# A change to a kernel

A Trainium2 kernel in raw Bass for eight cores. Each change is traced through the code before it is run; then its result is given, and at the end why.

## The inputs

From the reference program:

~~~python
D_MODEL = 1024
BATCH = 16
SEQ = 2048
DEPTH = 1
HEAD_DIM = 64
ATTN_GROUPS = ((128, 1), (512, 4), (2048, 16))
ATTN_WIDTH = 3 * D_MODEL // 4
N_ATTN_HEADS = ATTN_WIDTH // HEAD_DIM
HEADS_PER_GROUP = N_ATTN_HEADS // len(ATTN_GROUPS)
ATTN_OUT_WIDTH = HEADS_PER_GROUP * HEAD_DIM
FOURIER_WIDTH = D_MODEL // 4
FOURIER_GROUPS = 4
FOURIER_GROUP_DIM = FOURIER_WIDTH // FOURIER_GROUPS
ROPE_THETA = 500000.0
ROPE_DIM = HEAD_DIM // 4
MEM_LEN = 256
CROSS_HEADS = 4
CROSS_HEAD_DIM = D_MODEL // CROSS_HEADS
D_FF = 4 * D_MODEL
QUERY_BLOCK = 64
EPS = 1e-6
IN_WIDTH = FOURIER_WIDTH + 3 * ATTN_WIDTH + 2 * D_MODEL
NEG_BIG = -1e30
kernel_name = 'hybrid_fourier_dilated_encoder_block'
def setup_inputs(seed: int = 0) -> dict:
    key = jax.random.key(seed)
    ks = jax.random.split(key, 20)
    f32 = jnp.float32
    def nrm(k, shape, fan_in):
        return jax.random.normal(k, shape, f32) * (fan_in ** -0.5)
    def gain(k, shape):
        return 1.0 + 0.01 * jax.random.normal(k, shape, f32)
    return {
        'x': jax.random.normal(ks[0], (BATCH, SEQ, D_MODEL), f32),
        'mem': jax.random.normal(ks[1], (BATCH, MEM_LEN, D_MODEL), f32),
        'norm_mix': gain(ks[2], (DEPTH, D_MODEL)),
        'w_in': nrm(ks[3], (DEPTH, D_MODEL, IN_WIDTH), D_MODEL),
        'fourier_mix': nrm(ks[4], (DEPTH, FOURIER_GROUPS, FOURIER_GROUP_DIM, FOURIER_GROUP_DIM), FOURIER_GROUP_DIM),
        'w_fourier_branch': nrm(ks[5], (DEPTH, FOURIER_WIDTH, D_MODEL), FOURIER_WIDTH),
        'w_attn_branch': nrm(ks[6], (DEPTH, ATTN_OUT_WIDTH, D_MODEL), ATTN_OUT_WIDTH),
        'w_mix_out': nrm(ks[7], (DEPTH, D_MODEL, D_MODEL), D_MODEL),
        'norm_cross': gain(ks[8], (DEPTH, D_MODEL)),
        'norm_mem': gain(ks[9], (DEPTH, D_MODEL)),
        'w_cq': nrm(ks[10], (DEPTH, D_MODEL, D_MODEL), D_MODEL),
        'w_ckv': nrm(ks[11], (DEPTH, D_MODEL, 2 * D_MODEL), D_MODEL),
        'w_co': nrm(ks[12], (DEPTH, D_MODEL, D_MODEL), D_MODEL),
        'norm_mlp': gain(ks[13], (DEPTH, D_MODEL)),
        'w_up': nrm(ks[14], (DEPTH, D_MODEL, D_FF), D_MODEL),
        'w_down': nrm(ks[15], (DEPTH, D_FF, D_MODEL), D_FF),
        'norm_final': gain(ks[16], (D_MODEL,)),
    }
~~~

## The kernel

This version passes the check below. Parts that the changes do not touch are left out, as marked.

~~~python
import contextlib
import numpy as np
import ml_dtypes
import concourse.bass as bass
import concourse.mybir as mybir
from concourse.bass_utils import run_bass_kernel_spmd
F32 = mybir.dt.float32
BF16 = mybir.dt.bfloat16
AF = mybir.ActivationFunctionType
ALU = mybir.AluOpType
S = 2048
D = 1024
NT = 16
# ... lines 14 to 16 left out
class Edge:
    def __init__(self, name, sem, values):
        self.name = name
        self.sem = sem
        self.values = values.setdefault(name, {})
        self.n = 0
    def one(self, key):
        self.n += 1
        self.values[key] = self.n
        return 1
    def dma(self, key):
        self.n += 16
        self.values[key] = self.n
        return 16
    def at(self, key):
        return self.values.get(key, 1)
# ... lines 33 to 36 left out
    def wait_ge(self, sem, value):
        if self.past.get(sem.num, 0) < value:
            self.past[sem.num] = value
            self.e.wait_ge(sem, value)
# ... lines 41 to 46 left out
        before = self.ends[b]
# ... lines 48 to 50 left out
    def ring(self, edge, key, lo=0):
# ... lines 52 to 65 left out
        before = self.ends.get(self.order[i - self.n], self.none) if i >= self.n else self.none
# ... lines 67 to 71 left out
def host_constants():
# ... lines 73 to 77 left out
    for p in range(128):
# ... lines 79 to 81 left out
        elif e < 16:
# ... lines 83 to 118 left out
    for p in range(128):
# ... lines 120 to 122 left out
        elif e < 16:
# ... lines 124 to 157 left out
def key_tiles_of(g):
# ... lines 159 to 162 left out
    def run(a):
        r, j = divmod(a, L)
# ... lines 165 to 177 left out
def emit(nseq, values):
    nc = bass.Bass("TRN2", target_bir_lowering=False)
    dr = {}
    dr['x'] = nc.dram_tensor("x", [nseq, S, D], F32, kind="ExternalInput").ap()
    dr['mem'] = nc.dram_tensor("mem", [nseq, 256, D], F32, kind="ExternalInput").ap()
    for name, shp in W_SPECS:
        dr[name] = nc.dram_tensor(name, shp, F32, kind="ExternalInput").ap()
    for name, shp, dt in CONST_SPECS:
        dr[name] = nc.dram_tensor(name, shp, dt, kind="ExternalInput").ap()
    out_d = nc.dram_tensor("out", [nseq, S, D], F32, kind="ExternalOutput").ap()
    sizes = [('const', 2816), ('memnT', 2048), ('wring', NSLOT * 4096), ('hT', 8 * 2048), ('temps', 4096),
             ('yfT', 2 * 2048), ('ya', 4 * 2048), ('X', 16 * 1024 * 2), ('U', 15360)]
    off, total = {}, 0
    for name, n in sizes:
        off[name] = total
        total += n
    with contextlib.ExitStack() as es:
# ... lines 195 to 197 left out
        def edge(name):
            if name not in edges:
                edges[name] = Edge(name, es.enter_context(nc.semaphore(name)), values)
            return edges[name]
        def view(at, size, dt=BF16, pat=None, **kw):
            v = A[:, at:at + size]
            if dt == F32:
                v = v.bitcast(F32)
            return v.rearrange(pat, **kw) if pat else v
        def psf(b):
            return PSt[:, b, :]
        c0 = off['const']
# ... lines 210 to 218 left out
        ST = view(c0 + 1920, 384, F32)
# ... lines 220 to 222 left out
        memnT = view(off['memnT'], 2048, pat="p (c m) -> p c m", c=8)
        wslots = [view(off['wring'] + i * 4096, 4096, pat="p (a b) -> p a b", a=8) for i in range(NSLOT)]
        hT = view(off['hT'], 8 * 2048, pat="p (c t) -> p c t", c=8)
        xn = [view(off['temps'] + i * 1024, 1024) for i in range(4)]
        yfT = view(off['yfT'], 2 * 2048, pat="p (c t) -> p c t", c=2)
        yaT = view(off['ya'], 4096, pat="p (c t) -> p c t", c=2)
        ropec = view(off['ya'], 2048)
        ropes = view(off['ya'] + 2048, 2048)
        rt = [view(off['ya'] + 4096 + i * 1024, 1024, F32) for i in range(4)]
        KT = view(off['ya'] + 4096, 2048, pat="p (c m) -> p c m", c=8)
        VT = view(off['ya'] + 6144, 2048, pat="p (c m) -> p c m", c=8)
        PT = [view(off['temps'] + i * 1024, 1024, pat="p (h q) -> p h q", h=2) for i in range(2)]
        qb = [[view(o + i * 512, 512) for i in range(2)] for o in (off['X'] + 29504, off['temps'] + 2048)]
        mask1 = view(off['temps'] + 3072, 512)
        rden = [view(off['temps'] + 2048 + i * 1024, 1024, F32) for i in range(2)]
        X0, U0 = off['X'], off['U']
        xres = view(X0, 16 * 2048, F32, pat="p (n d) -> p n d", n=16)
        xin = [[view(o + i * 2048, 2048, F32) for i in range(4)] for o in (X0 + 8192, off['ya'])]
        memst = [view(off['yfT'] + i * 2048, 2048, F32) for i in range(2)]
# ... lines 242 to 257 left out
        mask0 = view(X0 + 31360, 1024)
        merged = [view(o, 4096, pat="p (c t) -> p c t", c=8) for o in (X0 + 16384, X0 + 20480, X0 + 24576, U0 + 4096)]
        gt = [view(U0 + i * 1024, 1024, F32) for i in range(4)]
        wfb = view(X0 + 28672, 2048, pat="p (k j) -> p k j", k=2)
        wab = view(X0 + 30720, 2048, pat="p (k j) -> p k j", k=2)
        KW = [view(o, 4096, pat="p (c m) -> p c m", c=4) for o in (off['ya'], U0 + 11264)]
        VW = [view(o, 4096, pat="p (h j) -> p h j", h=4) for o in (off['yfT'], U0)]
        PTc = [view(o, 4096, pat="p (n t) -> p n t", n=8) for o in (off['ya'] + 4096, U0 + 4096)]
        rdc = [view(U0 + 8192 + i * 1024, 1024, F32) for i in range(2)]
# ... lines 267 to 272 stand in the diff
        none = (never, None)
        values.setdefault('never', {})[None] = 0
        const_in = [edge('const_in%d' % i) for i in range(14)]
        x_in = [edge('x_in%d' % i) for i in range(4)]
        mem_in = [edge('mem_in%d' % i) for i in range(2)]
        w_in = [edge('w_in%d' % i) for i in range(NSLOT)]
        dft_in = [edge('dft_in%d' % i) for i in range(3)]
        rope_in = [edge('rope_in%d' % i) for i in range(2)]
        mask_in = [edge('mask_in%d' % i) for i in range(2)]
        wfb_in, wab_in, gfin_in = edge('wfb_in'), edge('wab_in'), edge('gfin_in')
        xr_in = [edge('xr_in%d' % i) for i in range(NT)]
        out_sent = [edge('out_sent%d' % i) for i in range(2)]
        setup_done = edge('setup_done')
# ... lines 286 to 291 stand in the diff
        dft_read, sin_put, yf_put = edge('dft_read'), edge('sin_put'), edge('yf_put')
        qk_mm, qb_put, perm_mm = edge('qk_mm'), edge('qb_put'), edge('perm_mm')
        cos_put, sinr_put, qk_put = edge('cos_put'), edge('sinr_put'), edge('qk_put')
        pads_put, v_mm, v_put = edge('pads_put'), edge('v_mm'), edge('v_put')
        s_mm, p_exp, o_mm = edge('s_mm'), edge('p_exp'), edge('o_mm')
        p_mask = {'dve': edge('p_mask_dve'), 'pool': edge('p_mask_pool')}
        o_put = [edge('o_put_act'), edge('o_put_dve'), edge('o_put_dve')]
        den_ln, den_put, ya_put = edge('den_ln'), edge('den_put'), edge('ya_put')
        gate_mm = [edge('gate_mm%d' % i) for i in range(4)]
        tanh_put, branch_put, merged_put = edge('tanh_put'), edge('branch_put'), edge('merged_put')
        mix_mm, x1_put = edge('mix_mm'), edge('x1_put')
        k_mm, k_put, vt_mm, vt_put = edge('k_mm'), edge('k_put'), edge('vt_mm'), edge('vt_put')
# ... lines 304 to 310 left out
        pe, act, dve, pool, sp = Queue(nc.tensor), Queue(nc.scalar), Queue(nc.vector), Queue(nc.gpsimd), Queue(nc.sync)
# ... lines 312 to 316 left out
            return wp.slot.get(key, 0)
        def weights_of(g, n):
            return PT[ALL_STEPS.index((g, n)) % 2]
        def step_before(g, n, k=1):
            i = ALL_STEPS.index((g, n)) - k
            return ALL_STEPS[i] if i >= 0 else None
        def masker(g, n):
            return 'pool' if g == 2 or g == 1 and n % 2 == 1 else 'dve'
        def norm_index(s, which, t):
# ... lines 326 to 331 stand in the diff
            if g == 0:
                return 'qk'[n // 2 % 2], n % 2, n // 4
            return 'qk'[n // 8], n // 4 % 2, n % 4
        def cast_of(s, g, n):
            return qb[0 if s == 0 and g == 0 else 1][n % 2]
        def pe_turn(s, which, t):
            n = norm_index(s, which, t)
            b, (e, k) = ps.ring(hT_put, n)
            pe.wait_ge(e.sem, e.at(k))
            pe.wait_ge(const_in[0].sem, const_in[0].at(0))
            pe.wait_ge(xn_put.sem, xn_put.at(n))
            pb = psf(b).bitcast(BF16)
            for dc in range(8):
                i = pe.e.transpose(pb[:, dc * 128:(dc + 1) * 128], xn[n % 4][:, dc * 128:(dc + 1) * 128], ident)
            i.then_inc(turned.sem, turned.one(n))
# ... lines 347 to 356 left out
        def pe_u(s, tg):
            i = slot((s, 'u'))
            pe.wait_ge(w_in[i].sem, w_in[i].at((s, 'u')))
            pe.wait_ge(hT_put.sem, hT_put.at(norm_index(s, 'x', tg * 4 + 3)))
            for j in range(2):
                b, (e, k) = ps.ring(u_put, (s, tg, j))
                pe.wait_ge(e.sem, e.at(k))
                for dc in range(8):
                    m = mm(psf(b), wslots[i][:, dc, j * 128:(j + 1) * 128], hT[:, dc, tg * 512:(tg + 1) * 512], dc == 0, dc == 7)
# ... lines 366 to 400 left out
        def pe_project(s, g, n, lo):
# ... lines 402 to 406 left out
            for dc in range(8):
                m = mm(psf(b), wslots[i][:, dc, c * 128:(c + 1) * 128], hT[:, dc, tg * 512:(tg + 1) * 512], dc == 0, dc == 7)
# ... lines 409 to 416 left out
        def pe_values(s, g, t, lo):
# ... lines 418 to 422 left out
            for dc in range(8):
                for r, (at, step, count) in enumerate(runs):
                    out = PSt[r * 64:r * 64 + count, b, 0:256]
                    m = mm(out, hT[:, dc, bass.ds(at, count, step=step)], wslots[i][:, dc, 0:256], dc == 0, dc == 7, len(runs) > 1)
            m.then_inc(v_mm.sem, v_mm.one((s, g, t)))
            wp.end((s, 'v', g), v_mm, (s, g, t))
        def pe_first_group(s):
            if s == 0:
                for t in range(4):
                    pe_turn(s, 'x', t)
            for tg in range(NTG):
                pe_u(s, tg)
                for i in range(4):
# ... lines 436 to 439 left out
                    if s == 0 and tg < 3:
                        pe_turn(s, 'x', n + 4)
            for t in range(16):
# ... lines 443 to 447 left out
                if s == 0 and t in (12, 13):
                    pe_turn(s, 'mem', t - 12)
# ... lines 450 to 482 left out
        def pe_attend(s, g):
            for n in range(len(STEPS[g])):
# ... lines 485 to 488 left out
                elif n < 4:
# ... lines 490 to 497 left out
                elif n < 4:
# ... lines 499 to 501 left out
        def pe_memory_key(s, fc):
# ... lines 503 to 507 left out
            for dc in range(8):
                m = mm(psf(b)[:, 0:256], wslots[i][:, dc, (fc % 4) * 128:(fc % 4 + 1) * 128], memnT[:, dc, :], dc == 0, dc == 7)
            m.then_inc(k_mm.sem, k_mm.one((s, fc)))
            wp.end(key, k_mm, (s, fc))
        def pe_memory_value(s, fc):
# ... lines 513 to 517 left out
            for dc in range(8):
                m = mm(psf(b)[:, 0:256], wslots[i][:, dc, (fc % 4) * 128:(fc % 4 + 1) * 128], memnT[:, dc, :], dc == 0, dc == 7)
            m.then_inc(vt_mm.sem, vt_mm.one((s, fc)))
            wp.end(key, vt_mm, (s, fc))
# ... lines 522 to 547 left out
        def pe_gates(s):
# ... lines 549 to 552 left out
            for half in range(2):
                for tg in range(NTG):
                    cols = slice(tg * 512, (tg + 1) * 512)
                    for mc in range(half * 4, half * 4 + 4):
                        part = slice((mc % 4) * 128, (mc % 4 + 1) * 128)
                        for which, name in enumerate('fa'):
# ... lines 559 to 561 left out
                            b, (e, k) = ps.ring(tanh_put, (s, tg, mc, which), 6 if (tg, mc) == (0, 0) else 0)
                            pe.wait_ge(e.sem, e.at(k))
                            for dc in range(8):
                                m = mm(psf(b), wslots[i][:, dc, part], hT[:, dc, cols], dc == 0, dc == 7)
                            m.then_inc(gate_mm[which].sem, gate_mm[which].one((s, tg, mc)))
                            wp.end(key, gate_mm[which], (s, tg, mc))
                            if (tg, mc, which) == (0, 0, 0):
# ... lines 569 to 573 left out
                        m.then_inc(gate_mm[2].sem, gate_mm[2].one((s, tg, mc)))
# ... lines 575 to 579 left out
                        m.then_inc(gate_mm[3].sem, gate_mm[3].one((s, tg, mc)))
        def pe_mix(s, tg):
            pe.wait_ge(merged_put.sem, merged_put.at((s, tg, 7)))
            for tt in range(4):
                for nh in range(2):
                    key = (s, 'mix', nh)
                    i = slot(key)
                    pe.wait_ge(w_in[i].sem, w_in[i].at(key))
                    b, (e, k) = ps.ring(x1_put, (s, tg, tt, nh))
                    pe.wait_ge(e.sem, e.at(k))
                    for fc in range(8):
                        m = mm(psf(b), merged[tg][:, fc, tt * 128:(tt + 1) * 128], wslots[i][:, fc, :], fc == 0, fc == 7)
                    m.then_inc(mix_mm.sem, mix_mm.one((s, tg, tt, nh)))
                    wp.end(key, mix_mm, (s, tg, tt, nh))
                for n in range(2):
                    if tg < 2:
# ... lines 596 to 606 stand in the diff
                    b, (e, k) = ps.ring(cp_put, (s, tg, h, mt))
                    pe.wait_ge(e.sem, e.at(k))
                    for dc in range(8):
                        at = h * 256 + mt * 128
                        m = mm(psf(b), KW[dc // 4][:, dc % 4, at:at + 128], hT[:, dc, cols], dc == 0, dc == 7)
                    m.then_inc(cs_mm.sem, cs_mm.one((s, tg, h, mt)))
                if h > 0:
                    pe_cross_sums(s, tg, h - 1)
        def pe_cross_sums(s, tg, h):
            b, (e, k) = ps.ring(cd_ln, (s, tg, h))
            pe.wait_ge(e.sem, e.at(k))
            pe.wait_ge(cp_put.sem, cp_put.at((s, tg, h, 1)))
            pe.wait_ge(const_in[1].sem, const_in[1].at(0))
            for mt in range(2):
                m = mm(psf(b), ones, PTc[tg % 2][:, 2 * h + mt, :], mt == 0, mt == 1)
            m.then_inc(cd_mm.sem, cd_mm.one((s, tg, h)))
        def pe_cross_out(s, tg):
            pe.wait_ge(vw_put.sem, vw_put.at((s, 15)))
            pe.wait_ge(pn_put.sem, pn_put.at((s, tg, 3)))
            for tt in range(4):
                for nh in range(2):
                    b, (e, k) = ps.ring(x2_put, (s, tg, tt, nh))
                    pe.wait_ge(e.sem, e.at(k))
                    for n in range(8):
                        m = mm(psf(b), PTc[tg % 2][:, n, tt * 128:(tt + 1) * 128], VW[n % 2][:, n // 2, nh * 512:(nh + 1) * 512], n == 0, n == 7)
# ... lines 632 to 653 stand in the diff
                    pe.wait_ge(w_in[i].sem, w_in[i].at(key))
                    b, (e, k) = ps.ring(relu_put, (s, p, tg, fc))
                    pe.wait_ge(e.sem, e.at(k))
                    for dc in range(8):
                        m = mm(psf(b), wslots[i][:, dc, (fc % 4) * 128:(fc % 4 + 1) * 128], hT[:, dc, tg * 512:(tg + 1) * 512], dc == 0, dc == 7)
                    m.then_inc(up_mm.sem, up_mm.one((s, p, tg, fc)))
                    if tg == 3:
                        wp.end(key, up_mm, (s, p, tg, fc))
            def down(p, tg):
                pe.wait_ge(a2_put.sem, a2_put.at((s, p, tg, 7)))
                for tt in range(4):
# ... lines 665 to 669 left out
                        pe.wait_ge(e.sem, e.at(k))
                        for fc in range(8):
                            m = mm(psf(b), a2T[tg % 2][:, fc, tt * 128:(tt + 1) * 128], wslots[i][:, fc, :], fc == 0, fc == 7)
                        m.then_inc(down_mm.sem, down_mm.one((s, p, tg, tt, nh)))
                        if tg == 3 and tt == 3:
                            wp.end(key, down_mm, (s, p, tg, tt, nh))
                    if p == 3 and s + 1 < nseq:
                        pe_turn(s + 1, 'x', tg * 4 + tt)
                        if tg == 3 and tt >= 2:
# ... lines 679 to 687 stand in the diff
                    down(p, tg)
        def pe_program():
            for s in range(nseq):
                pe_first_group(s)
                for g in range(3):
                    pe_attend(s, g)
                pe_gates(s)
                for tg in range(NTG):
                    pe_mix(s, tg)
                pe_cross(s)
                pe_mlp(s)
        def staged_free(queue, s, t):
            k = out_sent[t % 2].values
            queue.wait_ge(out_sent[t % 2].sem, k.get((s, t - 2), k.get((s - 1, t + 14), 0)))
        def act_mean(n, xt, out):
            c = stat_column(n)
            act.e.activation(out=out, in_=xt, func=AF.Square, accum_out=ST[:, c:c + 1]).then_inc(squared.sem, squared.one(n))
# ... lines 705 to 712 stand in the diff
            act.wait_ge(x_in[t % 4].sem, x_in[t % 4].at((s, t)))
            act_stats(norm_index(s, 'x', t), xin[min(s, 1)][t % 4])
        def act_stats_mem(s, t):
            act.wait_ge(mem_in[t].sem, mem_in[t].at(s))
            act_stats(norm_index(s, 'mem', t), memst[t])
        def act_stats_final(s, t):
            act.wait_ge(x3_put.sem, x3_put.at((s, 3, t // 4, t % 4, 1)))
            act_mean(norm_index(s, 'fin', t), xres[:, t, :], junk)
        def act_u(s, tg):
# ... lines 722 to 777 left out
        def act_memory(s, n):
# ... lines 779 to 782 left out
            else:
                act.wait_ge(vt_mm.sem, vt_mm.at((s, n - 8)))
# ... lines 785 to 812 left out
        def act_gates(s):
            act_inverse(s, 0)
            for n, (tg, mc) in enumerate(GATE_BLOCKS):
                for which in range(2):
                    act.wait_ge(gate_mm[which].sem, gate_mm[which].at((s, tg, mc)))
                    if n > 0:
                        act.wait_ge(branch_put.sem, branch_put.at((s, *GATE_BLOCKS[n - 1], which)))
                    act.e.activation(out=gt[which], in_=psf(ps.of(tanh_put, (s, tg, mc, which))), func=AF.Tanh, scale=0.5).then_inc(tanh_put.sem, tanh_put.one((s, tg, mc, which)))
                if mc == 1 and tg < 3:
                    act_inverse(s, tg + 1)
        def act_stats_of(s, which, tg, put, last):
            for tt in range(4):
                act.wait_ge(put.sem, put.at(last(tt)))
                act_stats(norm_index(s, which, tg * 4 + tt), xres[:, tg * 4 + tt, :])
        def act_mix(s, tg):
            for tt in range(4):
# ... lines 829 to 840 left out
                        act.e.activation(out=VW[mt][:, h, half * 512:(half + 1) * 512], in_=psf(ps.of(vw_put, (s, n))), func=AF.Copy).then_inc(vw_put.sem, vw_put.one((s, n)))
                act.wait_ge(x1_put.sem, x1_put.at((s, tg, tt, 1)))
                act_stats(norm_index(s, 'cross', t), xres[:, t, :])
        def act_cross_scores(s, tg):
            for h in range(4):
                for mt in range(2):
                    act.wait_ge(cs_mm.sem, cs_mm.at((s, tg, h, mt)))
                    if tg > 1:
                        act.wait_ge(co_mm.sem, co_mm.at((s, tg - 2, 3, 1)))
                    act.e.activation(out=PTc[tg % 2][:, 2 * h + mt, :], in_=psf(ps.of(cp_put, (s, tg, h, mt))), func=AF.Exp, scale=1.0 / 16.0).then_inc(cp_put.sem, cp_put.one((s, tg, h, mt)))
                if h > 0:
                    act_cross_inverse(s, tg, h - 1)
        def act_cross_inverse(s, tg, h):
            act.wait_ge(cd_mm.sem, cd_mm.at((s, tg, h)))
            if tg * 4 + h > 1:
                act.wait_ge(pn_put.sem, pn_put.at((s, *divmod(tg * 4 + h - 2, 4))))
            act.e.activation(out=rdc[h % 2], in_=psf(ps.of(cd_ln, (s, tg, h))), func=AF.Ln).then_inc(cd_ln.sem, cd_ln.one((s, tg, h)))
            act.wait_ge(cd_ln.sem, cd_ln.at((s, tg, h)))
# ... lines 859 to 866 stand in the diff
                act_stats_of(s, 'mlp', tg, x2_put, lambda tt: (s, tg, tt, 1))
                if tg < 2:
                    act_cross_scores(s, tg + 2)
        def act_mlp(s):
            def up(p, tg):
                for fc in range(8):
                    n = (p * 4 + tg) * 8 + fc
                    act.wait_ge(up_mm.sem, up_mm.at((s, p, tg, fc)))
                    if n >= 2:
                        q, r = divmod(n - 2, 32)
                        act.wait_ge(a2_put.sem, a2_put.at((s, q, r // 8, r % 8)))
                    act.e.activation(out=rl[n % 2], in_=psf(ps.of(relu_put, (s, p, tg, fc))), func=AF.Relu).then_inc(relu_put.sem, relu_put.one((s, p, tg, fc)))
            for p in range(4):
# ... lines 880 to 883 left out
                for tg in range(NTG):
                    if tg + 1 < NTG:
                        up(p, tg + 1)
                    if p == 3:
                        for t in range(tg * 4, tg * 4 + 4):
# ... lines 889 to 891 left out
                            elif s + 1 < nseq and t < 14:
# ... lines 893 to 897 left out
                for g in range(3):
                    act_attend(s, g)
                act_gates(s)
                for tg in range(NTG):
                    act_mix(s, tg)
                act_cross(s)
                act_mlp(s)
        def dve_scale(n, xt):
# ... lines 906 to 911 stand in the diff
            pin = psf(ps.of(hT_put, n)).bitcast(BF16).rearrange("p (c t) -> p c t", c=8)
            gb = gT[:, gi, :].unsqueeze(2).to_broadcast([128, 8, 128])
            dve.e.tensor_tensor(dst, pin, gb, ALU.mult).then_inc(hT_put.sem, hT_put.one(n))
        def dve_turned_x(s, which, gi, t):
            dve_turned(norm_index(s, which, t), gi, hT[:, :, t * 128:(t + 1) * 128])
        def dve_setup():
            dve.e.memset(negh, -0.5).then_inc(setup_done.sem, setup_done.one('half'))
            dve.wait_ge(setup_done.sem, setup_done.at('half'))
# ... lines 920 to 969 left out
        def dve_cos(s, g, n):
# ... lines 971 to 976 left out
            elif g > 0:
                dve.wait_ge(qk_put.sem, qk_put.at((s, g - 1, 14 + n)))
            dve.e.tensor_tensor(rt[2 * (n % 2)], psf(ps.of(cos_put, (s, g, n))), ropec[:, cols], ALU.mult).then_inc(cos_put.sem, cos_put.one((s, g, n)))
        def dve_sin(s, g, n):
# ... lines 981 to 984 left out
            dve.e.tensor_tensor(rt[2 * (n % 2) + 1], psf(ps.of(sinr_put, (s, g, n))), ropes[:, cols], ALU.mult).then_inc(sinr_put.sem, sinr_put.one((s, g, n)))
        def dve_scale_x(s, t):
            dve_scale(norm_index(s, 'x', t), xin[min(s, 1)][t % 4])
        def dve_scale_mem(s, t):
            dve_scale(norm_index(s, 'mem', t), memst[t])
        def dve_turned_mem(s, t):
            dve_turned(norm_index(s, 'mem', t), 2, memnT[:, :, t * 128:(t + 1) * 128])
        def dve_first_group(s):
            if s == 0:
                for t in range(4):
                    dve_scale_x(s, t)
                    if t > 0:
                        dve_turned_x(s, 'x', 0, t - 1)
                dve_turned_x(s, 'x', 0, 3)
            for tg in range(NTG):
                for i in range(4):
# ... lines 1001 to 1004 left out
                    if s == 0 and tg < 3:
# ... lines 1006 to 1008 left out
                        dve_turned_x(s, 'x', 0, n + 4)
# ... lines 1010 to 1020 left out
        def masked(queue, s, g, n):
            v = STEPS[g][n]
            queue.wait_ge(p_exp.sem, p_exp.at((s, g, n)))
            p = weights_of(g, n)
            if g == 2:
                p = p.rearrange("p h (j q) -> p (h j) q", j=4)
                return queue.e.tensor_tensor(p, p, band.unsqueeze(1).to_broadcast([128, 8, 128]), ALU.mult)
            queue.wait_ge(mask_in[0].sem, mask_in[0].at(s))
            queue.wait_ge(mask_in[1].sem, mask_in[1].at(s))
            mk = mask1 if v['mask'] == 1024 else mask0[:, v['mask']:v['mask'] + 512]
            return queue.e.tensor_tensor(p, p, mk.unsqueeze(1).to_broadcast([128, 2, 512]), ALU.mult)
# ... lines 1032 to 1058 left out
        def dve_divide(s, tg):
            cols = slice(tg * 512, (tg + 1) * 512)
            for c in range(2):
                dve.wait_ge(den_put.sem, den_put.at((s, tg, c)))
                for par in range(2):
                    rows = slice(par * 64, par * 64 + 64)
                    dve.e.tensor_tensor(yaT[rows, c, cols], acc[rows, 2 * c + par, cols], rden[c][rows, :], ALU.mult).then_inc(ya_put.sem, ya_put.one((s, tg, c, par)))
        def dve_gates(s):
            dve_divide(s, 0)
            for n, (tg, mc) in enumerate(GATE_BLOCKS):
                for which in range(2):
                    dve.wait_ge(tanh_put.sem, tanh_put.at((s, tg, mc, which)))
                    dve.wait_ge(gate_mm[2 + which].sem, gate_mm[2 + which].at((s, tg, mc)))
                    if n > 0:
                        dve.wait_ge(merged_put.sem, merged_put.at((s, *GATE_BLOCKS[n - 1])))
                    b = ps.of(branch_put, (s, tg, mc, which))
                    dve.e.scalar_tensor_tensor(gt[2 + which], gt[which], 1.0, psf(b), ALU.add, ALU.mult).then_inc(branch_put.sem, branch_put.one((s, tg, mc, which)))
                if mc == 1 and tg < 3:
                    dve_divide(s, tg + 1)
        def dve_mix(s, tg):
            for tt in range(4):
                t = tg * 4 + tt
                dve.wait_ge(xr_in[t].sem, xr_in[t].at(s))
                for nh in range(2):
                    dve.wait_ge(mix_mm.sem, mix_mm.at((s, tg, tt, nh)))
# ... lines 1084 to 1094 stand in the diff
            dve.e.tensor_tensor(p, p, rdc[h % 2].unsqueeze(1).to_broadcast([128, 2, 512]), ALU.mult).then_inc(pn_put.sem, pn_put.one((s, tg, h)))
        def dve_cross_out(s, tg):
            for tt in range(4):
                t = tg * 4 + tt
                for nh in range(2):
                    dve.wait_ge(co_mm.sem, co_mm.at((s, tg, tt, nh)))
                    o = xres[:, t, nh * 512:(nh + 1) * 512]
                    dve.e.tensor_tensor(o, psf(ps.of(x2_put, (s, tg, tt, nh))), o, ALU.add).then_inc(x2_put.sem, x2_put.one((s, tg, tt, nh)))
# ... lines 1103 to 1122 stand in the diff
                    for h in range(3):
# ... lines 1124 to 1132 stand in the diff
                        if p == 3 and s + 1 < nseq:
                            dve_scale_x(s + 1, t)
                            if t >= 14:
                                dve_scale_mem(s + 1, t - 14)
                        for nh in range(2):
                            dve.wait_ge(down_mm.sem, down_mm.at((s, p, tg, tt, nh)))
                            if p > 0:
                                dve.wait_ge(x3_put.sem, x3_put.at((s, p - 1, tg, tt, nh)))
                            o = xres[:, t, nh * 512:(nh + 1) * 512]
# ... lines 1142 to 1144 left out
                        if p == 3 and s + 1 < nseq:
                            dve_turned_x(s + 1, 'x', 0, t)
# ... lines 1147 to 1150 left out
        def dve_final(s, t):
            c = stat_column(norm_index(s, 'fin', t))
            dve.wait_ge(rstd_put.sem, rstd_put.at(norm_index(s, 'fin', t)))
            dve.wait_ge(gfin_in.sem, gfin_in.at(s))
            staged_free(dve, s, t)
            dve.e.scalar_tensor_tensor(ostage[t % 2], xres[:, t, :], ST[:, 128 + c:129 + c], gfin, ALU.mult, ALU.mult).then_inc(out_put.sem, out_put.one((s, t)))
# ... lines 1157 to 1167 left out
        def pool_power(n):
            c = stat_column(n)
            pool.wait_ge(mean_put.sem, mean_put.at(n))
            pool.e.tensor_tensor(ST[:, 128 + c:129 + c], ST[:, 64 + c:65 + c], negh[:, 0:1], ALU.pow).then_inc(rstd_put.sem, rstd_put.one(n))
        def pool_powers(s, which, tg):
            for tt in range(4):
                pool_power(norm_index(s, which, tg * 4 + tt))
        def piece(key, src):
            i, (e, k) = wp.put(key)
            pool.wait_ge(edges[e].sem, edges[e].at(k))
            pool.e.dma_start(out=wslots[i][:, :, 0:src.shape[-1]], in_=src).then_inc(w_in[i].sem, w_in[i].dma(key))
        def columns(name, c, n):
            return dr[name][:, c:c + n].rearrange("(k p) j -> p k j", p=128)
# ... lines 1181 to 1185 left out
        def down_piece(s, p, i):
            piece((s, 'dn', p, i), dr['w_down'][p * 1024:(p + 1) * 1024, i * 512:(i + 1) * 512].rearrange("(k p) j -> p k j", p=128))
# ... lines 1188 to 1203 left out
        def pool_attend(s, g):
# ... lines 1205 to 1210 left out
            for n in range(len(STEPS[g])):
# ... lines 1212 to 1219 left out
                if (g, n) == (2, 0):
# ... lines 1221 to 1223 left out
                    pool.e.dma_start(out=wfb, in_=dr['w_fourier_branch'].rearrange("(k p) j -> p k j", p=128)).then_inc(wfb_in.sem, wfb_in.dma(s))
                    pool.e.dma_start(out=wab, in_=dr['w_attn_branch'].rearrange("(k p) j -> p k j", p=128)).then_inc(wab_in.sem, wab_in.dma(s))
# ... lines 1226 to 1238 left out
        def pool_mlp(s):
            def up(p, tg):
                for fc in range(8):
                    n = (p * 4 + tg) * 8 + fc
                    pool.wait_ge(relu_put.sem, relu_put.at((s, p, tg, fc)))
                    pool.e.tensor_tensor(a2T[tg % 2][:, fc, :], rl[n % 2], rl[n % 2], ALU.mult).then_inc(a2_put.sem, a2_put.one((s, p, tg, fc)))
            down_piece(s, 0, 1)
            for p in range(4):
# ... lines 1247 to 1249 left out
                for tg in range(NTG):
# ... lines 1251 to 1256 left out
                    if p == 3:
                        for t in range(tg * 4, tg * 4 + 4):
                            pool_power(norm_index(s, 'fin', t))
                            if s + 1 < nseq and t < 12:
                                pool_power(norm_index(s + 1, 'x', t + 4))
                            elif s + 1 < nseq and t < 14:
                                pool_power(norm_index(s + 1, 'mem', t - 12))
# ... lines 1264 to 1270 left out
        def pool_gain(i):
            nm = list(GAINS)[i]
            pool.e.dma_start(out=gT[:, i, :], in_=dr[nm].rearrange("(c p) -> p c", p=128), allow_slow_non_contiguous=True).then_inc(const_in[10 + i].sem, const_in[10 + i].dma(0))
        def pool_first_group(s):
            if s == 0:
                pool_gain(0)
                piece((s, 'u'), columns('w_in', 0, 256))
                pool.wait_ge(setup_done.sem, setup_done.at('eps'))
                pool_power(norm_index(s, 'x', 0))
                piece((s, 'q', 0), columns('w_in', 256, 256))
                for t in range(1, 4):
                    pool_power(norm_index(s, 'x', t))
                piece((s, 'k', 0), columns('w_in', 1024, 256))
# ... lines 1284 to 1291 stand in the diff
                pool_rope(s, 0, n)
                if n == 7:
                    if s > 0:
                        pool.wait_ge(out_sent[0].sem, out_sent[0].at((s - 1, 14)))
                        pool.wait_ge(out_sent[1].sem, out_sent[1].at((s - 1, 15)))
                    pool_pads(s, 0)
                if n == 12:
                    piece((s, 'k', 1), columns('w_in', 1280, 256))
            piece((s, 'v', 1), columns('w_in', 2048, 256))
            if s == 0:
                for t in range(2):
                    pool_power(norm_index(s, 'mem', t))
            pool.wait_ge(yf_put.sem, yf_put.at((s, 1, 1, 1)))
            pool_pads(s, 1)
        def pool_program():
            for s in range(nseq):
# ... lines 1308 to 1317 left out
                for tg in range(NTG):
                    pool_powers(s, 'cross', tg)
# ... lines 1320 to 1324 left out
                for tg in range(NTG):
                    pool_powers(s, 'mlp', tg)
                pool_mlp(s)
        def sp_x(s, t):
            if s > 0:
                sp.wait_ge(co_mm.sem, co_mm.at((s - 1, 3, 3, 1)))
            if t >= 4:
                sp.wait_ge(xn_put.sem, xn_put.at(norm_index(s, 'x', t - 4)))
            sp.e.dma_start(out=xin[min(s, 1)][t % 4], in_=dr['x'][s][t * 128:(t + 1) * 128, :]).then_inc(x_in[t % 4].sem, x_in[t % 4].dma((s, t)))
        def sp_mem(s):
            for t in range(2):
# ... lines 1336 to 1341 stand in the diff
        def sp_constant(i, o, src):
            sp.e.dma_start(out=o, in_=src).then_inc(const_in[i].sem, const_in[i].dma(0))
        def sp_first():
            sp_constant(0, ident, dr['ident'])
            for t in range(4):
                sp_x(0, t)
            sp_constant(2, perm, dr['perm'])
            sp_rope(0)
            for t in range(4, NT):
                sp_x(0, t)
            sp_constant(1, ones, dr['ones'])
            sp_constant(3, band, dr['masks'][:, 1536:1664])
            sp_constant(4, bdcos, dr['bdcos'])
            sp_constant(5, bdsin, dr['bdsin'])
            sp_constant(6, altc, dr['alt'])
            for j in range(2):
                sp_constant(8 + j, fm32[:, j, :], dr['fourier_mix'][2 * j:2 * j + 2].rearrange("g c d -> (g c) d"))
            sp_mem(0)
        def sp_program():
            sp_first()
            for s in range(nseq):
                if s > 0:
                    sp.wait_ge(out_sent[0].sem, out_sent[0].at((s - 1, 14)))
                    sp.wait_ge(out_sent[1].sem, out_sent[1].at((s - 1, 15)))
                sp.e.dma_start(out=dftx, in_=dr['dft'][:, 4, :]).then_inc(dft_in[0].sem, dft_in[0].dma(s))
                sp.e.dma_start(out=dftm[:, 0:4, :], in_=dr['dft'][:, 0:4, :]).then_inc(dft_in[1].sem, dft_in[1].dma(s))
                sp.e.dma_start(out=dftm[:, 4:16, :], in_=dr['dft'][:, 5:17, :]).then_inc(dft_in[2].sem, dft_in[2].dma(s))
# ... lines 1369 to 1381 stand in the diff
                    for t in range(4):
                        sp_x(s + 1, t)
                    sp_mem(s + 1)
                for t in range(NT):
                    if s + 1 < nseq and t + 4 < NT:
                        sp_x(s + 1, t + 4)
                    if s + 1 < nseq and t == 13:
                        sp.wait_ge(xn_put.sem, xn_put.at(norm_index(s + 1, 'x', 13)))
                        sp_rope(s + 1)
                    sp.wait_ge(out_put.sem, out_put.at((s, t)))
                    sp.e.dma_start(out=out_d[s][t * 128:(t + 1) * 128, :], in_=ostage[t % 2]).then_inc(out_sent[t % 2].sem, out_sent[t % 2].dma((s, t)))
            for i in range(2):
                sp.wait_ge(out_sent[i].sem, out_sent[i].at((nseq - 1, 14 + i)))
# ... lines 1395 to 1431 left out
~~~

## The check

Each version is built for the chip and then run in the instruction-level simulator with its race detector on. The run must end, and the outputs must be finite and agree with the reference within bounds. A version can fail by a data race, a semaphore race, a deadlock, NaN or inf, wrong values, a read of memory that it has not written, or a refusal by the build. The simulator fills memory that was never written with NaN and refuses most reads of bytes that still belong to an earlier tile.

## Change 1, to the kernel above

~~~diff
--- before.py
+++ after.py
@@ -267,6 +267,7 @@
         a2T = [view(U0 + i * 4096, 4096, pat="p (c t) -> p c t", c=8) for i in range(2)]
         rl = [view(U0 + 8192 + i * 512, 512) for i in range(2)]
         junk = view(off['memnT'], 1024)
+        gain = view(off['memnT'], 2048, F32)
         ostage = [view(U0 + 9216 + i * 2048, 2048, F32) for i in range(2)]
         gfin = view(U0 + 13312, 2048, F32)
         never = edge('never')
@@ -286,6 +287,7 @@
         fm_cast, wz_mm, wz_put = edge('fm_cast'), edge('wz_mm'), edge('wz_put')
         squared, mean_put, rstd_put, xn_put = edge('squared'), edge('mean_put'), edge('rstd_put'), edge('xn_put')
         turned, hT_put = edge('turned'), edge('hT_put')
+        gain_in, hT_in = edge('gain_in'), [edge('hT_in%d' % i) for i in range(4)]
         u_mm, u_put, z_mm, folds = edge('u_mm'), edge('u_put'), edge('z_mm'), edge('folds')
         z_put = [edge('z_put_act'), edge('z_put_dve')]
         mid_mm, mid_put = edge('mid_mm'), edge('mid_put')
@@ -326,6 +328,18 @@
             if which == 'fin':
                 return nseq * 50 + s * 16 + t
             return s * 50 + {'x': 0, 'mem': 16, 'cross': 18, 'mlp': 34}[which] + t
+        def xn_free(queue, n):
+            s, t = divmod(n - 4, 50)
+            if n - 4 < 0:
+                return
+            if t < 18:
+                queue.wait_ge(turned.sem, turned.at(n - 4))
+            else:
+                key = (s, 'cross' if t < 34 else 'mlp', (t - 18) % 16)
+                queue.wait_ge(hT_in[key[2] % 4].sem, hT_in[key[2] % 4].at(key))
+        def hT_ready(s, which, tg):
+            for i in range(4):
+                pe.wait_ge(hT_in[i].sem, hT_in[i].at((s, which, tg * 4 + i)))
         def stat_column(n):
             return n % 32 if n < nseq * 50 else 32 + n % 16
         def qk_item(g, n):
@@ -596,11 +610,9 @@
                         pe_key_weights(s, (tg * 4 + tt) * 2 + n)
                     else:
                         pe_value_weights(s, ((tg - 2) * 4 + tt) * 2 + n)
-                if tg > 0:
-                    pe_turn(s, 'cross', (tg - 1) * 4 + tt)
         def pe_cross_scores(s, tg):
             cols = slice(tg * 512, (tg + 1) * 512)
-            pe.wait_ge(hT_put.sem, hT_put.at(norm_index(s, 'cross', tg * 4 + 3)))
+            hT_ready(s, 'cross', tg)
             pe.wait_ge(kw_put.sem, kw_put.at((s, 15)))
             for h in range(4):
                 for mt in range(2):
@@ -632,22 +644,17 @@
                     m.then_inc(co_mm.sem, co_mm.one((s, tg, tt, nh)))
                 if tt == 0 and tg < 3:
                     pe_cross_sums(s, tg + 1, 3)
-                if tg > 0:
-                    pe_turn(s, 'mlp', (tg - 1) * 4 + tt)
         def pe_cross(s):
             pe_cross_scores(s, 0)
-            for tt in range(4):
-                pe_turn(s, 'cross', 12 + tt)
-                if tt == 1:
-                    pe_cross_sums(s, 0, 3)
             pe_cross_scores(s, 1)
+            pe_cross_sums(s, 0, 3)
             for tg in range(NTG):
                 pe_cross_out(s, tg)
                 if tg < 2:
                     pe_cross_scores(s, tg + 2)
         def pe_mlp(s):
             def up(p, tg):
-                pe.wait_ge(hT_put.sem, hT_put.at(norm_index(s, 'mlp', tg * 4 + 3)))
+                hT_ready(s, 'mlp', tg)
                 for fc in range(8):
                     key = (s, 'up', p, fc // 4)
                     i = slot(key)
@@ -679,9 +686,6 @@
                             pe_turn(s + 1, 'mem', tt - 2)
             for p in range(4):
                 up(p, 0)
-                if p == 0:
-                    for tt in range(4):
-                        pe_turn(s, 'mlp', 12 + tt)
                 for tg in range(NTG):
                     if tg + 1 < NTG:
                         up(p, tg + 1)
@@ -705,8 +709,8 @@
             act.wait_ge(squared.sem, squared.at(n))
             act.e.activation(out=ST[:, 64 + c:65 + c], in_=ST[:, c:c + 1], func=AF.Identity, scale=1.0 / D, bias=negh[:, 1:2]).then_inc(mean_put.sem, mean_put.one(n))
         def act_stats(n, xt):
+            xn_free(act, n)
             if n >= 4:
-                act.wait_ge(turned.sem, turned.at(n - 4))
                 act.wait_ge(xn_put.sem, xn_put.at(n - 4))
             act_mean(n, xt, xn[n % 4])
         def act_stats_x(s, t):
@@ -859,8 +863,8 @@
             act.e.activation(out=rdc[h % 2], in_=rdc[h % 2], func=AF.Exp, scale=-1.0).then_inc(cd_put.sem, cd_put.one((s, tg, h)))
         def act_cross(s):
             act_cross_scores(s, 0)
+            act_cross_scores(s, 1)
             act_cross_inverse(s, 0, 3)
-            act_cross_scores(s, 1)
             for tg in range(NTG):
                 if tg < 3:
                     act_cross_inverse(s, tg + 1, 3)
@@ -906,6 +910,12 @@
             c = stat_column(n)
             dve.wait_ge(rstd_put.sem, rstd_put.at(n))
             dve.e.tensor_scalar_mul(xn[n % 4], xt, ST[:, 128 + c:129 + c]).then_inc(xn_put.sem, xn_put.one(n))
+        def dve_scale_gain(s, which, t):
+            n = norm_index(s, which, t)
+            c = stat_column(n)
+            dve.wait_ge(rstd_put.sem, rstd_put.at(n))
+            dve.wait_ge(gain_in.sem, gain_in.at((s, which)))
+            dve.e.scalar_tensor_tensor(xn[n % 4], xres[:, t, :], ST[:, 128 + c:129 + c], gain, ALU.mult, ALU.mult).then_inc(xn_put.sem, xn_put.one(n))
         def dve_turned(n, gi, dst):
             dve.wait_ge(const_in[10 + gi].sem, const_in[10 + gi].at(0))
             dve.wait_ge(turned.sem, turned.at(n))
@@ -1084,11 +1094,9 @@
                     o = xres[:, t, nh * 512:(nh + 1) * 512]
                     dve.e.scalar_tensor_tensor(o, psf(ps.of(x1_put, (s, tg, tt, nh))), 0.5, o, ALU.mult, ALU.add).then_inc(x1_put.sem, x1_put.one((s, tg, tt, nh)))
                 if t > 0:
-                    dve_scale(norm_index(s, 'cross', t - 1), xres[:, t - 1, :])
-                if tg > 0:
-                    dve_turned_x(s, 'cross', 1, (tg - 1) * 4 + tt)
+                    dve_scale_gain(s, 'cross', t - 1)
             if tg == 3:
-                dve_scale(norm_index(s, 'cross', 15), xres[:, 15, :])
+                dve_scale_gain(s, 'cross', 15)
         def dve_cross_divide(s, tg, h):
             dve.wait_ge(cd_put.sem, cd_put.at((s, tg, h)))
             p = PTc[tg % 2][:, 2 * h:2 * h + 2, :]
@@ -1103,20 +1111,15 @@
                 if tt == 0 and tg < 3:
                     dve_cross_divide(s, tg + 1, 3)
                 if t > 0:
-                    dve_scale(norm_index(s, 'mlp', t - 1), xres[:, t - 1, :])
-                if tg > 0:
-                    dve_turned_x(s, 'mlp', 3, t - 4)
+                    dve_scale_gain(s, 'mlp', t - 1)
             if tg == 3:
-                dve_scale(norm_index(s, 'mlp', 15), xres[:, 15, :])
+                dve_scale_gain(s, 'mlp', 15)
         def dve_cross(s):
             for h in range(3):
                 dve_cross_divide(s, 0, h)
-            for tt in range(4):
-                dve_turned_x(s, 'cross', 1, 12 + tt)
-                if tt == 1:
-                    dve_cross_divide(s, 0, 3)
             for h in range(3):
                 dve_cross_divide(s, 1, h)
+            dve_cross_divide(s, 0, 3)
             for tg in range(NTG):
                 dve_cross_out(s, tg)
                 if tg < 2:
@@ -1124,9 +1127,6 @@
                         dve_cross_divide(s, tg + 2, h)
         def dve_mlp(s):
             for p in range(4):
-                if p == 0:
-                    for tt in range(4):
-                        dve_turned_x(s, 'mlp', 3, 12 + tt)
                 for tg in range(NTG):
                     for tt in range(4):
                         t = tg * 4 + tt
@@ -1284,8 +1284,7 @@
             piece((s, 'v', 0), columns('w_in', 1792, 256))
             piece((s, 'q', 1), columns('w_in', 512, 256))
             if s == 0:
-                for i in range(1, 4):
-                    pool_gain(i)
+                pool_gain(2)
             for n in range(16):
                 if s == 0 and n < 12 and n % 4 == 0:
                     pool_powers(s, 'x', n // 4 + 1)
@@ -1336,6 +1335,15 @@
                 if s > 0:
                     sp.wait_ge(co_mm.sem, co_mm.at((s - 1, 3, 3, 1)))
                 sp.e.dma_start(out=memst[t], in_=dr['mem'][s][t * 128:(t + 1) * 128, :]).then_inc(mem_in[t].sem, mem_in[t].dma(s))
+        def sp_gain(s, which):
+            sp.e.dma_start(out=gain, in_=dr['norm_' + which].partition_broadcast(128)).then_inc(gain_in.sem, gain_in.dma((s, which)))
+        def sp_turn(s, which, t):
+            n = norm_index(s, which, t)
+            sp.wait_ge(gate_mm[1].sem, gate_mm[1].at((s, 3, 7)))
+            sp.wait_ge(xn_put.sem, xn_put.at(n))
+            sp.e.dma_start(out=hT[:, :, t * 128:(t + 1) * 128], in_=xn[n % 4], transpose=True).then_inc(hT_in[t % 4].sem, hT_in[t % 4].dma((s, which, t)))
+        def sp_residual(s, t):
+            sp.e.dma_start(out=xres[:, t, :], in_=dr['x'][s][t * 128:(t + 1) * 128, :]).then_inc(xr_in[t].sem, xr_in[t].dma(s))
         def sp_rope(s):
             sp.e.dma_start(out=ropec, in_=dr['ropec']).then_inc(rope_in[0].sem, rope_in[0].dma(s))
             sp.e.dma_start(out=ropes, in_=dr['ropes']).then_inc(rope_in[1].sem, rope_in[1].dma(s))
@@ -1369,13 +1377,23 @@
                 sp.e.dma_start(out=mask0, in_=dr['masks'][:, 0:1024]).then_inc(mask_in[0].sem, mask_in[0].dma(s))
                 sp.wait_ge(turned.sem, turned.at(norm_index(s, 'mem', 1)))
                 sp.e.dma_start(out=mask1, in_=dr['masks'][:, 1024:1536]).then_inc(mask_in[1].sem, mask_in[1].dma(s))
+                sp.wait_ge(vt_mm.sem, vt_mm.at((s, 7)))
+                sp_gain(s, 'cross')
                 sp.wait_ge(ya_put.sem, ya_put.at((s, 3, 1, 1)))
-                for t in (0, 1, 2, 3, 4, 5, 6, 7, 14, 15, 8, 9, 10, 11, 12, 13):
-                    if t == 14:
-                        sp.wait_ge(gate_mm[3].sem, gate_mm[3].at((s, 3, 7)))
-                    if 8 <= t < 14:
-                        sp.wait_ge(mix_mm.sem, mix_mm.at((s, t // 2 - 4, 3, 1)))
-                    sp.e.dma_start(out=xres[:, t, :], in_=dr['x'][s][t * 128:(t + 1) * 128, :]).then_inc(xr_in[t].sem, xr_in[t].dma(s))
+                for t in range(8):
+                    sp_residual(s, t)
+                sp.wait_ge(gate_mm[3].sem, gate_mm[3].at((s, 3, 7)))
+                for t in (14, 15):
+                    sp_residual(s, t)
+                for t in range(NT):
+                    if t % 4 == 3 and t < 12:
+                        sp.wait_ge(mix_mm.sem, mix_mm.at((s, t // 4, 3, 1)))
+                        for i in range(2):
+                            sp_residual(s, 8 + t // 4 * 2 + i)
+                    sp_turn(s, 'cross', t)
+                sp_gain(s, 'mlp')
+                for t in range(NT):
+                    sp_turn(s, 'mlp', t)
                 sp.wait_ge(co_mm.sem, co_mm.at((s, 3, 3, 1)))
                 sp.e.dma_start(out=gfin, in_=dr['norm_final'].partition_broadcast(128)).then_inc(gfin_in.sem, gfin_in.dma(s))
                 if s + 1 < nseq:
~~~

### Trace

1. The hunks in order.
 - `gain`: F32 view over all 2048 bf16 columns of `memnT`; `junk` is its first half.
 - New semaphores `gain_in` and `hT_in0..3`.
 - `xn_free` and `hT_ready` helpers.
 - PE loses the `pe_turn` calls for 'cross' and 'mlp'; `pe_cross` becomes scores 0, scores 1, sums (0,3); `up` waits through `hT_ready`.
 - `act_stats` waits through `xn_free`; `act_cross` becomes scores 0, scores 1, inverse (0,3).
 - DVE gains `dve_scale_gain`, loses the cross and mlp `dve_turned_x` calls; `dve_cross` divides (0,0..2), (1,0..2), then (0,3).
 - Pool loads only gains 0 and 2.
 - SP gains `sp_gain`, `sp_turn` (DMA transpose into `hT`), `sp_residual`, and a new order.

2. Is `gain` free when written? `sp_gain(s, 'cross')` follows `vt_mm.at((s, 7))`. `memnT` is read by `pe_memory_key` and `pe_memory_value`, and PE matmuls complete in program order. Whether every key matmul is issued before value 7 is in left-out lines. The mlp load follows `sp_turn(s, 'cross', 15)`, which waits `xn_put` of cross 15; every cross read of `gain` on DVE lies before that. `gain_in` goes 16 then 32, and the 16 has been consumed before the second DMA is issued. Closed for the mlp load.

3. Are the gain columns still loaded where needed? `dve_turned` now runs only with gi 0 and 2; `pool_gain(0)` and `pool_gain(2)` raise const_in[10] and [12]. The new `scalar_tensor_tensor` has SBUF inputs and a [P,1] scalar, all starting at partition 0. Legal.

4. `xn` reuse. Cross 0 is n=18, n-4=14, so `turned` of x 14. Cross 4 is n=22, 18, so key (s,'cross',0) on hT_in[0]. Mlp 0 is n=34, 30: cross 12. Next x 0 is n=50, 46: mlp 12. Slots agree, since (n-4)%4 = n%4. Can two transposes be in flight on one `hT_in[i]`? The DMA for t+4 waits `xn_put`, which passes through `rstd_put`, `mean_put` and ACT's wait on the DMA for t. One at a time.

5. `hT` overwrite. Cross transposes wait `gate_mm[1]` at (3,7), the last gate matmul reading `hT`; `gate_mm[0]` precedes it on PE. An mlp transpose of t needs `xn_put`, hence `x2_put`, hence `co_mm` of tg=t//4, which PE issues after scores tg. That write is ordered.

6. The transpose itself: bf16, 128 partitions, issued from SP, SBUF destination, 256-byte column offsets. The Trainium skill's DMA page asks for 2-byte data, partitions in sixteens, 32-byte alignment and HWDGE; these hold. It also requires transposing streams to be serialized; every printed transposing DMA is on SP's one stream. Whether the builder accepts a [128,8,128] output for a [128,1024] input, the Trainium skill does not say.

7. SP order in the mix: does a turn block a residual that it depends on? Turn 7 needs DVE at t=8, needing residual 8, issued at t=3. Turn 11 needs residual 12, issued just before it after `mix_mm` (2,3,1). Turn 14 needs residual 15, issued before the loop. ACT at cross 7 needs turn 3, which waits only on `mix_mm` (0,3,1), already past. No cycle here.

8. Now the moved (0,3) work. `act_cross_scores` at each h>0 calls `act_cross_inverse(s, tg, h - 1)`. New ACT order of inverses: (0,0), (0,1), (0,2), then within scores 1: (1,0), (1,1), (1,2), and only then (0,3). The inverse keeps its printed, unchanged guard:
 `if tg * 4 + h > 1: act.wait_ge(pn_put.sem, pn_put.at((s, *divmod(tg * 4 + h - 2, 4))))`.
 That guard frees `rdc[h % 2]` by naming the inverse two places earlier in the order 0,1,2,3 per tg. Does it still name something already produced?

9. By hand, s=0. `pn_put` counts in DVE emission order: (0,0)=1, (0,1)=2, (0,2)=3, (1,0)=4, (1,1)=5, (1,2)=6, (0,3)=7.
 - (0,2): 2-2=0, waits (0,0)=1. Met.
 - (1,0): 4-2=2, waits (0,2)=3. Met; ACT writes `rdc[0]`, raises `cd_put`; DVE divides (1,0), `pn_put`=4.
 - (1,1): 5-2=3, divmod gives (0,3), so ACT waits `pn_put` ≥ 7.
 `Queue.wait_ge` skips a wait only when a value at least as large was already waited for; the earlier one was 3.

10. Can anything raise `pn_put` to 7? DVE's next divide is (1,1), with `dve.wait_ge(cd_put.sem, cd_put.at((s, tg, h)))`. ACT raises that `cd_put` only after the blocked wait. DVE is in order, so (1,2) and (0,3) stand behind it. ACT's own inverse (0,3) also stands behind. The shown increments of `pn_put` are all in `dve_cross_divide`. So ACT waits on DVE and DVE on ACT, with `pn_put` stuck at 4.

11. Was this closed before the change? Formerly ACT ran (0,3) before scores 1 and DVE divided (0,3) before (1,0), giving (0,3)=4 and (1,0)=5; the guard's (0,3) was then reachable. For tg 2 the order stays natural: (1,3) precedes (2,0). Only the moved (0,3) breaks it.

12. PE does not rescue it: it can issue scores 1 and sums (0,3), but `pe_cross_out(s, 0)` waits `pn_put.at((s, tg, 3))`, the same 7.

13. Weighing. The cycle at ACT inverse (1,1) is certain on every schedule, at s=0. The builder's view of the 3-D transpose output is the only earlier doubt and rests on unseen behaviour. The buffer changes traced show no race. The forecast is that the kernel will stop in the cross attention, with ACT waiting for `pn_put` 7 and DVE for `cd_put` of (1,1).

Verdict before the run: it deadlocks (chance of passing: 3 in 100).

### Result

The version deadlocked.

~~~text
DeadlockException: Deadlock detected!
simulate(): machine quiescent with 5 timeline(s) still parked — deadlock:
  Core 0: DVE waits for ACT, ACT waits for DVE.
  Core 0: DVE is stuck at I-16781 (EventSemaphore, just before kernel.py:1103): cd_put (Sem220) is 4 and must be >= 5. ACT I-13660 (Activation, kernel.py:863) would add 1, but comes 3 instructions after I-13657, where ACT is stuck; 27 more instructions would add to it.
  Core 0: ACT is stuck at I-13657 (EventSemaphore, just before kernel.py:861): pn_put (Sem221) is 4 and must be >= 7. DVE I-16782 (TensorTensor, kernel.py:1103) would add 1, but comes 1 instruction after I-16781, where DVE is stuck; 27 more instructions would add to it.
  Core 0: PE is stuck at I-3546 (EventSemaphore, just before kernel.py:317): pn_put (Sem221) is 4 and must be >= 7. DVE I-16782 (TensorTensor, kernel.py:1103) would add 1, but comes 1 instruction after I-16781, where DVE is stuck; 27 more instructions would add to it.
  Core 0: PL is stuck at I-18972 (EventSemaphore, just before kernel.py:1171): mean_put (Sem159) is 34 and must be >= 35. ACT I-13682 (Activation, kernel.py:710) would add 1, but comes 25 instructions after I-13657, where ACT is stuck; 97 more instructions would add to it.
  Core 0: SP is stuck at I-20100 (EventSemaphore, just before kernel.py:1344): xn_put (Sem161) is 34 and must be >= 35. DVE I-16799 (TensorScalarPtr, kernel.py:918) would add 1, but comes 18 instructions after I-16781, where DVE is stuck; 65 more instructions would add to it.
~~~

## Trying a fix

Steps 8 to 10 found it: ACT's wait for `pn_put` 7 against 4 is inverse (1,1) naming (0,3), while DVE awaits `cd_put` 5. The guard also names too early a divide for (0,3) and (1,3). It must name each half of `rdc`'s real previous user.

~~~diff
--- before.py
+++ after.py
@@ -858,5 +858,6 @@
             act.wait_ge(cd_mm.sem, cd_mm.at((s, tg, h)))
             if tg * 4 + h > 1:
-                act.wait_ge(pn_put.sem, pn_put.at((s, *divmod(tg * 4 + h - 2, 4))))
+                last = {(1, 1): (0, 1), (0, 3): (1, 1), (1, 3): (0, 3)}.get((tg, h), divmod(tg * 4 + h - 2, 4))
+                act.wait_ge(pn_put.sem, pn_put.at((s, *last)))
             act.e.activation(out=rdc[h % 2], in_=psf(ps.of(cd_ln, (s, tg, h))), func=AF.Ln).then_inc(cd_ln.sem, cd_ln.one((s, tg, h)))
             act.wait_ge(cd_ln.sem, cd_ln.at((s, tg, h)))
~~~

At s=0, (1,1) now waits for 2, (0,3) for 5 and (1,3) for 7, each already issued ahead on DVE; every other inverse keeps its correct predecessor. No buffer or count changes. The stop shows the cross transposes were built and ran, but their values, the mlp transposes and the second sequence are still unproved. The element order of the transposed output is the chief remaining doubt. Chance of passing: 82 in 100.

The patched version passed the check.

The pass bears out that naming the real previous user of `rdc` cures the stop, and that the transposes, mlp values and second sequence hold; the patched version was not run on a chip. No part of the change is given up. The entry for (1,3) adds no needed order: `pe_cross_out(s, 0)` already waits for divide (0,3) before sums (1,3). The entry for (0,3) was not tested alone.

## Why change 1 failed

The deciding rule is that a reuse guard has to hold for the order in which the engines emit: it has to cover the buffer's last user there, unless another wait already orders that user, and two in-order queues cannot each wait for work behind the other's wait. It comes from the code and the message. Natural (tg, h) order protected the guard before. The Trainium skill's PSUM page calls the ScalarE and VectorE queues strict FIFO, so a chip would hang too (not run).

The trace in hindsight. The forecast was right, and steps 9, 10 and 12 decided it.

Step 11 is incomplete in "Only the moved (0,3) breaks it". The guard of inverse (0,3) itself names (0,1), while divide (1,1) is by then the last reader of `rdc[1]`. Had the stop alone been removed, nothing printed would have ordered that divide before ACT's rewrite.

Step 7 is false in "which waits only on `mix_mm` (0,3,1)": turn 3 also waits `gate_mm[1]` (3,7) and `xn_put` of cross 3; there is still no cycle. Step 13 is false in "the only earlier doubt": step 2 had left open whether the key matmuls read `memnT` before `gain` overwrites it.

Step 2 rested partly on left-out lines. The patched version keeps that load and the 3-D transpose output, so the build accepts the latter and no race was reported on the former.

To carry over. When one item of a pipeline is moved to another place, recompute every reuse guard that names its predecessor by index arithmetic. Check both that the item it names is still produced earlier in the new order and that it is still the buffer's last user, or that another wait already orders the real last user, as for (1,3) here.
